# A change to a kernel

A Trainium2 kernel in raw Bass. Each change is traced through the code before it is run; then its result is given, and at the end why.

## The inputs

From the reference program:

~~~python
D_MODEL = 2048
BATCH = 1
SEQ = 256
DEPTH = 1
HEAD_DIM = 128
N_HEADS_TOTAL = D_MODEL // HEAD_DIM
N_HEADS_A = N_HEADS_TOTAL // 2
N_HEADS_B = N_HEADS_TOTAL - N_HEADS_A
DIFF_QK_DIM = HEAD_DIM // 2
WIDTH_A = N_HEADS_A * HEAD_DIM
WIDTH_B = N_HEADS_B * HEAD_DIM
MIX_WIDTH = WIDTH_A + WIDTH_B
IN_PROJ_WIDTH = 3 * WIDTH_A + 3 * WIDTH_B
DILATED_PATTERNS = ((128, 1), (512, 4), (2048, 16))
D_FF = -(-8 * D_MODEL // (3 * 256)) * 256
ROPE_THETA = 10000.0
RMS_EPS = 1e-6
Q_BLOCK = 128
MLSTM_HEADS = 8
MLSTM_QK_DIM = 128
MLSTM_V_DIM = 256
MLSTM_QK_WIDTH = MLSTM_HEADS * MLSTM_QK_DIM
MLSTM_V_WIDTH = MLSTM_HEADS * MLSTM_V_DIM
CHUNK = 64
CONV_WIDTH = D_MODEL
CONV_GROUPS = 16
CONV_K = 3
EPS = 1e-6
SPLIT_WIDTHS = (
    MLSTM_QK_WIDTH, MLSTM_QK_WIDTH,
    MLSTM_V_WIDTH, MLSTM_V_WIDTH, MLSTM_V_WIDTH,
    MLSTM_HEADS, MLSTM_HEADS,
    CONV_WIDTH, CONV_WIDTH, CONV_WIDTH, CONV_WIDTH,
    D_MODEL, D_MODEL,
)
IN_WIDTH = sum(SPLIT_WIDTHS)
def setup_inputs(seed=0):
    out = dict(first_inputs(seed))
    for name, value in second_inputs(seed + 1).items():
        if name != "x":
            out[name + "_2"] = value
    return out
def setup_inputs(seed=0):
    import zlib
    import numpy as np
    out = dict(_drawn_inputs(seed))
    spreads = {}
    factors = {'g_pre_attn': 3.55,
     'g_out_a': 4.558,
     'lambda_q1': 4.378,
     'lambda_k1': 8.0,
     'lambda_q2': 200.0,
     'g_subln_b': 6.363,
     'g_post_attn': 3.449,
     'g_pre_ffn': 2.77,
     'g_post_ffn': 3.972,
     'norm1_w_2': 6.491,
     'b_ada_2': 5.319,
     'headnorm_w_2': 200.0,
     'lambda_k2': 3.005}
    for name, (base, spread) in spreads.items():
        noise = np.random.default_rng([zlib.crc32(name.encode()), seed]).standard_normal(out[name].shape)
        drawn = base * np.exp(spread * noise) if base else spread * noise
        out[name] = __import__('jax').numpy.asarray(drawn.astype(out[name].dtype))
    for name, factor in factors.items():
        out[name] = (out[name] * factor).astype(out[name].dtype)
    return out
~~~

## The kernel

This version passes the check below. Parts that the changes do not touch are left out, as marked.

~~~python
import math
from collections import namedtuple
from contextlib import ExitStack
import numpy as np
import concourse.bass as bass
from concourse import mybir
F32 = mybir.dt.float32
F32R = mybir.dt.float32r
I32 = mybir.dt.int32
ALU = mybir.AluOpType
ACT = mybir.ActivationFunctionType
AX = mybir.AxisListType
RADD = bass.bass_isa.ReduceOp.add
P = 128
D = 2048
S = 256
NT = S // P
NK = D // P
HD = 128
NH = 8
QKD = 64
# ... lines 22 to 29 left out
LAMBDA_INIT = 0.8 - 0.6 * math.exp(0.0)
EPS = 1e-6
BIG = 1e30
SQUARES_BOUND = 3.4028235e38 / 256
RAWS = 4
HLS = 4
# ... lines 36 to 53 left out
EARLY = 3
# ... lines 55 to 57 left out
SUMS = [1, 2, 3, 4, 5, 6, 7, 9, 11, 12]
# ... lines 59 to 117 left out
class Section:
    def __init__(self, plan, name, body, n_iter, groups=0, per_slot_dmas=1):
        self.name, self.body, self.n_iter, self.groups = name, body, n_iter, groups
        self.n_chunks = len(body)
        self.n_halves = 2 * sum(kind == "W" for kind, *_ in body)
        self.n_ada = sum(kind == "A" for kind, *_ in body) // 8
        assert self.n_chunks % RAWS == 0 and self.n_halves % HLS == 0
        self.chunk0, self.half0, self.ada0, self.group0 = plan.chunks, plan.halves, plan.ada, plan.groups
        self.items, half, ada = [], 0, 0
# ... lines 127 to 138 left out
        self.before = list(plan.last)
# ... lines 140 to 146 left out
        plan.last = [self.freed(self.items[j], n - 1) for j in range(self.n_chunks - RAWS, self.n_chunks)]
# ... lines 148 to 151 left out
    def half(self, i, off):
        return self.half0 + i * self.n_halves + off
# ... lines 154 to 166 left out
class Plan:
    def __init__(self):
        self.chunks = self.halves = self.ada = self.groups = 0
        self.landed = [0] * RAWS
        self.last = [None] * RAWS
def first_body():
# ... lines 173 to 179 stand in the diff
            body.append(("A",))
    return body
def ffn_body():
    body = []
# ... lines 184 to 188 left out
def make_plan():
    plan = Plan()
    secs = {}
    def add(name, *a, **k):
        secs[name] = Section(plan, name, *a, **k)
# ... lines 194 to 204 left out
def build(nc, x, c, positions, w_ada, b_ada, g_pre_attn, w_in, g_out_a, lambda_q1, lambda_k1, lambda_q2,
# ... lines 206 to 208 left out
    secs = make_plan()
    ctx = ExitStack()
    with ctx:
# ... lines 212 to 216 left out
        PS = ctx.enter_context(nc.psum_tensor("PS", [P, 8, 512], F32))
        RAW = sb("RAW", [P, RAWS, 2048])
        HI = sb("HI", [P, HLS, 1024], F32R)
        LO = sb("LO", [P, HLS, 1024], F32R)
        XH = sb("XH", [P, NK, S], F32R)
        XL = sb("XL", [P, NK, S], F32R)
        X = sb("X", [P, NT, D])
        IDENT = sb("IDENT", [P, P])
        COL = sb("COL", [P, P])
        COL2 = COL[:, 96:114]
        CACT = sb("CACT", [P, 2, NK])
        MODT = sb("MODT", [64, P])
        SHB = sb("SHB", [P, 64])
        SCALE = sb("SCALE", [P, NK])
        MIXC = sb("MIXC", [P, 2])
# ... lines 232 to 234 left out
        SMALL = sb("SMALL", [P, 224])
        WIFH = sb("WIFH", [P, NK, 16], F32R)
        WIFL = sb("WIFL", [P, NK, 16], F32R)
        POSI = sb("POSI", [P, NT], I32)
# ... lines 239 to 241 left out
        POSF, RSTD, SQ, MEANSQ, ROOT = (SMALL[:, n:n + 2] for n in (0, 2, 4, 6, 8))
        LDOT, LEXP, LAM = SMALL[:, 10:12], SMALL[:, 12:14], SMALL[:, 14:15]
        MCOL = SMALL[:, 16:48].rearrange("p (g u h) -> p g u h", g=2, u=NT)
        MSQ, MROOT = SMALL[:, 48:64], SMALL[:, 64:80]
        HSQ, HROOT = SMALL[:, 80:112], SMALL[:, 112:144]
        DEN_A, DEN_B = SMALL[:, 144:145], SMALL[:, 145:146]
        NEG = lambda sc, n=1: SMALL[:, 146 + sc % 8:146 + sc % 8 + n]
        DEN = lambda sc, n=1: SMALL[:, 154 + sc % 8:154 + sc % 8 + n]
# ... lines 250 to 254 left out
        def region(at, *shape):
            n = int(np.prod(shape))
            assert at + n <= RF, (at, shape)
            v = R[:, at:at + n]
            if len(shape) == 2:
                return v.rearrange("p (a b) -> p a b", a=shape[0])
            if len(shape) == 3:
                return v.rearrange("p (a b c) -> p a b c", a=shape[0], b=shape[1])
            return v
        XN = region(0, NT, D)
        HT = region(4096, 4, 2 * S)
        JUNK = region(6144, 2048)
# ... lines 267 to 270 left out
        INV = region(17024, 96)
        LAMV = region(17120, 4, 64)
        LAMJ = region(17376, 64)
        VO = region(0, NT, 2048)
# ... lines 275 to 280 left out
        GGA = region(10240, 2048)
# ... lines 282 to 289 left out
        COS = region(20224, NT, 96)
        SIN = region(20416, NT, 96)
        OCB = region(20608, 2, HD)
# ... lines 293 to 300 stand in the diff
        V2 = region(4096, NT, 2048)
        YT = region(8192, NK, S)
# ... lines 303 to 316 left out
        GG2 = region(4096, 2048)
        G2 = region(6144, 1024)
# ... lines 319 to 327 stand in the diff
            head_ms head_root mix_rstd mix_ready mix_t mtb_ready part_out wo_sq wo_out y0_ready rows_in
            gg_in gg_ready post_done
            f_silu f_ready f_t xs_hi xs_lo m_in wif_hi wif_lo if_done if_ready if_t neg_f soft_f
# ... lines 331 to 342 left out
            def link(ins):
                count[0] += 1
                ins.then_inc(which, 1)
                eng.wait_ge(which, count[0])
# ... lines 347 to 349 left out
        FIRST_W = [it for it in secs["first"].items if it["kind"] == "W"]
# ... lines 351 to 358 left out
        def bank_of(g):
            return 2 * (g % 2)
# ... lines 361 to 368 left out
        def _(sp):
# ... lines 370 to 388 left out
            def stream(name):
                sec = secs[name]
                def emit(i):
                    for it in sec.items:
                        freed = sec.slot_free(i, it)
                        k = it["what"][0] + 4 * i
                        src = wides[name][bass.ds(now(k * P), P), :]
                        value = now(freed[1])
                        wait(sp, s.lo_ready if freed[0] == "W" else s.ada_step, value)
# ... lines 398 to 411 stand in the diff
                    g, k, _, _ = first_half(2 * n)
                    w, at, k = w_in[0], W_IN_COLS[g], 2 * k
# ... lines 414 to 451 left out
        def _(pool):
# ... lines 453 to 469 left out
            def gate_rows(a, bias, gain, GG, G1):
                for hf in range(2):
                    at = (a - ADA_BY_PE + hf) * 1024
                    cols = slice(hf * 1024, (hf + 1) * 1024)
# ... lines 474 to 495 left out
            for n, v in enumerate((g_pre_attn[0], g_pre_ffn[0], norm1_w_2[0])):
                pool.dma_start(VT[16 * n:16 * n + 16, :], v.rearrange("(t p) -> t p", p=P)).then_inc(s.small_in, 16)
            pool.dma_start(VT[48:96, :], conv_w_2[0].rearrange("j (t p) -> (j t) p", p=P)).then_inc(s.small_in, 16)
            pool.dma_start(VT[96:112, :], headnorm_w_2[0].rearrange("(t p) -> t p", p=P)).then_inc(s.small_in, 16)
            pool.dma_start(VT[112:113, :], g_out_a).then_inc(s.small_in, 16)
# ... lines 501 to 508 stand in the diff
            pool.dma_start(MASKB, k_mask_b).then_inc(s.mask_in, 16)
            pool.wait_ge(s.qk_t, 16)
            pool.dma_start(G_ROW, g_post_attn.to_broadcast([P, D])).then_inc(s.rows_in, 16)
            pool.wait_ge(s.s_done, 24)
            pool.dma_start(B_ROW, b_ada[:, 4096:6144].to_broadcast([P, D])).then_inc(s.rows_in, 16)
            for a in range(ADA_BY_PE, 16):
                reduce_ada(a)
# ... lines 516 to 524 stand in the diff
                .then_inc(s.m_in, 16)
            pool.dma_start(B_IF, b_in_2[0:1, GATES_AT:GATES_AT + 16].to_broadcast([P, 16])).then_inc(s.m_in, 16)
            pool.wait_ge(s.ha_t, 4)
            gate_rows(16, b_ada_2[:, 4096:6144], None, GG2, G2)
            pool.wait_ge(s.gg_ready, 2)
            pool.dma_start(NORMF, normf_w_2[None, :].to_broadcast([P, D])).then_inc(s.normf_in, 16)
        @block.scalar
        def _(act):
            link = chain(act, s.act_chain)
            def hi_half(sec, i, it, hf):
                h = sec.half(i, it["half"] + hf)
                if hf == 0:
                    act.wait_ge(landed[it["slot"]], sec.landed(i, it))
                wait(act, s.half_used, h + 1 - HLS)
                act.activation(HI[:, (it["half"] + hf) % HLS, :], RAW[:, it["slot"], hf * 1024:(hf + 1) * 1024],
                               ACT.Copy).then_inc(s.hi_ready, 1)
            def group_evac(g):
                q, sec = g % 2, secs["ffn"]
                act.wait_ge(s.half_used, sec.half(0, 16 * (g + 1)))
                wait(act, s.f_t, g - 1)
                act.activation(FG[:, q, :].rearrange("p (u n) -> p u n", u=NT),
                               PS[:, 4 * q:4 * q + 4:2, :], ACT.Silu).then_inc(s.f_silu, 1)
            def f_chunks(g):
                q = g % 2
                act.wait_ge(s.f_t, g + 1)
                act.activation(FT[:, 4 * g:4 * g + 4, :],
                               PS[:, 4 * q:4 * q + 2, :].rearrange("p b (k t) -> p (b k) t", t=S),
                               ACT.Copy).then_inc(s.group_out, 1)
            def stream(name):
                sec = secs[name]
# ... lines 555 to 566 stand in the diff
                    if u:
                        act.wait_ge(s.sq_done, squares.done)
                    squares.done += 1
                    act.activation(junk, src_of(u), ACT.Square, accum_out=SQ[:, u:u + 1]).then_inc(s.sq_done, 1)
            squares.done = 0
            def root(v):
                act.wait_ge(s.ms_ready, v + 1)
                act.activation(ROOT, MEANSQ, ACT.Sqrt).then_inc(s.root_ready, 1)
            def root_table():
                act.activation(SMALL[:, 174:175], ONES[:, 0:1], ACT.Sqrt)
            def row_norm(v, ready):
                sec = secs["ffn" if v == 2 else "second"]
                later = [it for it in sec.items if it["kind"] == "W"]
# ... lines 580 to 591 stand in the diff
            def modulate(t, n, at):
# ... lines 593 to 601 left out
                act.activation(XH[:, 2 * n:2 * n + 2, :], HT[:, n % 4, :].rearrange("p (k t) -> p k t", t=S), ACT.Copy)\
# ... lines 603 to 608 stand in the diff
            act.wait_ge(s.rstd_ready, 1)
            act.activation(XN[:, 0, :], X[:, 0, :], ACT.Copy, scale=RSTD[:, 0:1])
            act.activation(XN[:, 1, :], X[:, 1, :], ACT.Copy, scale=RSTD[:, 1:2]).then_inc(s.rows_normed, 1)
            for b in range(4):
# ... lines 613 to 622 stand in the diff
                if n == 0:
# ... lines 624 to 626 left out
                act.activation(XH[:, 2 * n:2 * n + 2, :], XT[:, 2 * n:2 * n + 2, :], ACT.Copy).then_inc(s.xh_ready, 1)
# ... lines 628 to 637 left out
            def unit_exps(e):
                nk = P * (unit(e)[1] + 1)
                act.wait_ge(s.neg_ready, e + 1)
                for sc in (2 * e, 2 * e + 1):
                    act.activation(PX[:, sc % 4, 0:nk], PX[:, sc % 4, 0:nk], ACT.Exp, bias=NEG(sc), scale=-1.0,
                                   accum_out=DEN(sc)).then_inc(s.exp_done, 1)
# ... lines 644 to 659 left out
            def unit_square(e):
                head, u = unit(e)
                act.wait_ge(s.oc_ready, e + 1)
                act.activation(OCB[:, e % 2, :], OCB[:, e % 2, :], ACT.Square, scale=1.0 / 16,
                               accum_out=HSQ[:, 16 * u + NH + head:16 * u + NH + head + 1]).then_inc(s.ssq_done, 1)
            def dilated_exps(i):
                act.wait_ge(s.neg_ready, 16 + i + 1)
                for u in range(NT):
                    sc, nk = 32 + 2 * i + u, P * (u + 1)
                    act.activation(PX[:, sc % 4, 0:nk], PX[:, sc % 4, 0:nk], ACT.Exp, bias=NEG(sc), scale=-1.0,
                                   accum_out=DEN(sc)).then_inc(s.exp_done, 1)
# ... lines 671 to 706 left out
            def mixa_hi(b):
                act.wait_ge(s.half_used, 88 + 2 * b + 2)
                act.wait_ge(s.mix_t, 5 + b)
                act.activation(XH[:, 4 * b:4 * b + 4, :], PS[:, 4:6, :].rearrange("p b (k t) -> p (b k) t", t=S), ACT.Copy,
                               scale=MIXC[:, 0:1]).then_inc(s.xh_ready, 1)
            def part_evac():
# ... lines 713 to 723 stand in the diff
                    qk_evac(*part)
# ... lines 725 to 771 left out
            act.wait_ge(s.mixc_ready, 1)
            act.wait_ge(s.xt_out, 4)
# ... lines 774 to 788 stand in the diff
                modulate(0, n, 32)
            sec = secs["ffn"]
            for it in sec.items:
# ... lines 792 to 794 left out
                for hf in range(2):
# ... lines 796 to 798 left out
                    if h >= 4:
                        hi_half(sec, 0, it, hf)
                    at = h % 16
                    if g and at == 3:
# ... lines 803 to 814 stand in the diff
            def soft_f():
                act.wait_ge(s.neg_f, 1)
                link(act.activation(ROW0, ROW0, ACT.Exp))
# ... lines 818 to 914 left out
            for h in range(HALVES_2 + EVAC):
# ... lines 916 to 922 left out
                if h == 8 * OUT_2:
                    root_table()
                beside(h)
# ... lines 926 to 949 stand in the diff
                for kk in range(4):
                    for u in range(NT):
# ... lines 952 to 983 stand in the diff
                emit(sec.n_iter - 1, True)
            def turn(src):
# ... lines 986 to 1010 left out
            used = [0, 0]
# ... lines 1012 to 1014 left out
            def ada_sum(a, hf):
# ... lines 1016 to 1135 left out
            for h in range(sec.n_halves):
                if h < 96:
                    g, n, start, stop = first_half(h)
                    bank = first_bank(g)
# ... lines 1140 to 1147 left out
                else:
                    g, k = W_OUT_CHUNKS[(h - 96) // 2]
                    n = 2 * k + h % 2
                    bank = 2 if h // 4 in (25, 27, 29) else 0
# ... lines 1152 to 1159 left out
                        pe.wait_ge(s.part_out, 1)
                    if h in (108, 110):
# ... lines 1162 to 1174 stand in the diff
                    continue
                g, k = it["what"]
                q = g % 2
                for hf in range(2):
                    h = it["half"] + hf
                    if k + hf == 0:
# ... lines 1181 to 1187 stand in the diff
                        f_turn(g - 1)
                    if g == 10 and k + hf == 13:
# ... lines 1190 to 1203 stand in the diff
                for k in (2 * pair, 2 * pair + 1):
                    for u in range(NT):
                        rows = slice(u * P, (u + 1) * P)
# ... lines 1207 to 1309 left out
        def _(dve):
# ... lines 1311 to 1314 left out
                dve.tensor_tensor(LO[:, slot, :], RAW[:, it["slot"], hf * 1024:(hf + 1) * 1024],
                                  HI[:, slot, :].bitcast(F32), ALU.subtract).then_inc(s.lo_ready, 1)
# ... lines 1317 to 1347 left out
            def gated(g):
                q = g % 2
                dve.wait_ge(s.f_silu, g + 1)
                v = FG[:, q, :].rearrange("p (u n) -> p u n", u=NT)
                dve.tensor_tensor(v, v, PS[:, 4 * q + 1:4 * q + 4:2, :], ALU.mult).then_inc(s.f_ready, 1)
            def stream(name):
                sec = secs[name]
                def emit(i):
                    for it in sec.items:
                        kk = it["what"][0]
                        k = 4 * i + kk
                        dve.wait_ge(s.xs_hi, k + 1)
# ... lines 1360 to 1365 stand in the diff
                dve.wait_ge(s.sq_done, squares)
# ... lines 1367 to 1376 stand in the diff
                dve.wait_ge(s.mod_ready, n + 4)
            def turned_low(t, n):
                pair = slice(2 * n, 2 * n + 2)
                dve.wait_ge(s.xh_ready, TURNED[t] + n + 1)
                dve.tensor_tensor(XL[:, pair, :], HT[:, n % 4, :].rearrange("p (k t) -> p k t", t=S), XH[:, pair, :].bitcast(F32),
                                  ALU.subtract).then_inc(s.x_ready, 1)
            def rows_and_first_halves(v, squares, t):
# ... lines 1384 to 1411 stand in the diff
                for quarter, dst in ((0.0, SIN), (0.25, COS)):
                    link(dve.tensor_scalar(ANK, ANG, 1.0 / (2 * math.pi), quarter, ALU.mult, ALU.add))
                    link(dve.tensor_scalar(ANK, ANK, ROUND, None, ALU.add))
                    link(dve.tensor_scalar(ANK, ANK, -ROUND, None, ALU.add))
                    link(dve.scalar_tensor_tensor(out=dst, in0=ANK, scalar=-TWO_PI_1, in1=ANG, op0=ALU.mult, op1=ALU.add))
                    for part in (TWO_PI_2, TWO_PI_3):
                        link(dve.scalar_tensor_tensor(out=dst, in0=ANK, scalar=-part, in1=dst, op0=ALU.mult, op1=ALU.add))
# ... lines 1419 to 1424 stand in the diff
            def first_scale(q):
                tiles = slice(4 * q, 4 * q + 4)
                dve.wait_ge(s.ada_sum, SUMS[q])
                v = SHB[:, 0:32].rearrange("p (s k) -> p s k", s=2)[:, :, tiles]
                dve.tensor_tensor(v, v, PS[:, 7, 0:8].rearrange("p (s k) -> p s k", s=2), ALU.add).then_inc(s.ada_out, 1)
                dve.wait_ge(s.ada_out, q + 1)
# ... lines 1431 to 1448 left out
            def rope(i):
# ... lines 1450 to 1454 left out
                half, tab = (QKD // 2, 64) if i < 4 else (HD // 2, 0)
# ... lines 1456 to 1534 left out
            def out_gain(n, g):
# ... lines 1536 to 1541 stand in the diff
                else:
                    dve.tensor_tensor(VO[:, :, cols], PS[:, bank:bank + 2, :], gain, ALU.mult).then_inc(s.wo_out, 1)
            def out_first_group():
                dve.wait_ge(s.half_used, 120)
                dve.wait_ge(s.part_out, 1)
                dve.tensor_tensor(VO[:, :, 0:512], PS[:, 2:4, :], PART, ALU.add).then_inc(s.y0_ready, 1)
            def beside_first(h):
# ... lines 1549 to 1592 left out
                if h == 123:
# ... lines 1594 to 1608 stand in the diff
                    if h < 8 * EARLY and h % (2 * EARLY) < 2:
# ... lines 1610 to 1612 left out
                    split_half(sec, 0, it, hf)
# ... lines 1614 to 1640 stand in the diff
                    ada_chunk(sec, it)
                    continue
                g = it["what"][0]
                for hf in range(2):
# ... lines 1645 to 1649 left out
                    if g and h % 16 == 5:
                        gated(g - 1)
            dve.wait_ge(s.mod_t, 1)
# ... lines 1653 to 1663 stand in the diff
                dve.wait_ge(s.if_done, 1)
                dve.tensor_tensor(GATE_T, PS[:, 4:6, 0:16], B_IF.unsqueeze(1).to_broadcast([P, NT, 16]), ALU.add)\
# ... lines 1666 to 1888 left out
~~~

## The check

Each version is built for the chip and then run in the instruction-level simulator with its race detector on. The run must end, and the outputs must be finite and agree with the reference within bounds. A version can fail by a data race, a semaphore race, a deadlock, NaN or inf, wrong values, a read of memory that it has not written, or a refusal by the build. The simulator fills memory that was never written with NaN and refuses most reads of bytes that still belong to an earlier tile.

## Change 1, to the kernel above

~~~diff
--- before.py
+++ after.py
@@ -173,7 +173,7 @@
     body = [("A",)] * 8
     for q in range(1, 4):
         for g in range(EARLY):
-            body += [("A",)] * (3, 3, 2)[g] + [("W", EARLY * (q - 1) + g)]
+            body += [("A",)] * (1, 3, 4)[g] + [("W", EARLY * (q - 1) + g)]
     for c in range(9, 64):
         body.append(("W", c))
         if c in ADA_BEHIND:
@@ -293,8 +293,7 @@
         OCA = [region(14336 + 256 * n, NT, HD) for n in range(4)]
         GG = region(17024, 2048)
         G1 = region(19072, 1024)
-        POSTT = region(0, 2048)
-        POSTJ = region(2048, 2048)
+        YG = region(0, NT, D)
         FT = region(0, NKF, S)
         FG = region(11264, 2, 1024)
         QK2 = region(0, NT, 2048)
@@ -319,9 +318,10 @@
         NORMF = region(6144, 2048)
         POST2 = region(0, 2, NT, 512)
         JUNK2 = region(8192, 512)
+        SQP = SMALL[:, 170:174].rearrange("p (u n) -> p u n", u=NT)
         SQ2 = SMALL[:, 176:184].rearrange("p (u i) -> p u i", u=NT)
-        names = """small_in c_in c_t x_in cols_t cols_ready mixc_ready cact_ready attn_in mask_in cs_done lam_ready
-            ada_step ada_sum ada_out acc_reduced sum_out mod_in mod_t mod_ready hi_ready lo_ready half_used group_out
+        names = """small_in c_in c_t x_in cols_t cols_ready mixc_ready cact_ready attn_in pos_in mask_in cs_done lam_ready
+            ada_step ada_sum ada_out acc_reduced sum_out mod_in mod_t mod_ready first_rows hi_ready lo_ready half_used group_out
             sq_done ms_ready root_ready rstd_ready rows_normed src_t xt_out pair_t pair_out xh_ready x_ready
             act_chain dve_chain pool_chain qk_out v_out qk_ready
             qk_t qt_ready s_done neg_ready exp_done t_ready scaled attn_ready r_ready pt_t pt_ready pv_done o_done oc_ready ssq_done
@@ -398,14 +398,17 @@
                         sp.dma_start(RAW[:, it["slot"], :], src).then_inc(landed[it["slot"]], 16)
                 looped(sp, sec, emit)
             sp.dma_start(IDENT[:], k_ident).then_inc(s.c_in, 16)
+            sp.dma_start(POSI[:], positions[0].rearrange("(u p) -> p u", p=P)).then_inc(s.pos_in, 16)
+            sp.dma_start(INV, k_inv.to_broadcast([P, 96])).then_inc(s.pos_in, 16)
             for n, v in enumerate((c[0], c_2[0])):
                 sp.dma_start(CT[16 * n:16 * n + 16, :], v.rearrange("(t p) -> t p", p=P)).then_inc(s.c_in, 16)
-            sp.dma_start(X[:], x[0].rearrange("(u p) d -> p u d", p=P)).then_inc(s.x_in, 16)
             sec = secs["first"]
             for it in sec.items:
                 slot_wait(sec, it)
                 if it["kind"] == "A":
                     ada_dma(sec, it)
+                    if it["j"] == 0:
+                        sp.dma_start(X[:], x[0].rearrange("(u p) d -> p u d", p=P)).then_inc(s.x_in, 16)
                     continue
                 n = it["what"][0]
                 if n < 48:
@@ -501,8 +504,6 @@
             pool.dma_start(VT[113:114, :], g_subln_b).then_inc(s.small_in, 16)
             pool.dma_start(MODT[0:32, :], b_ada[0, 0:4096].rearrange("(t p) -> t p", p=P)).then_inc(s.small_in, 16)
             pool.dma_start(MODT[32:64, :], b_ada[0, 6144:10240].rearrange("(t p) -> t p", p=P)).then_inc(s.small_in, 16)
-            pool.dma_start(POSI[:], positions[0].rearrange("(u p) -> p u", p=P)).then_inc(s.attn_in, 16)
-            pool.dma_start(INV, k_inv.to_broadcast([P, 96])).then_inc(s.attn_in, 16)
             for n, v in enumerate((lambda_q1, lambda_k1, lambda_q2, lambda_k2)):
                 pool.dma_start(LAMV[:, n, :], v.to_broadcast([P, QKD])).then_inc(s.attn_in, 16)
             pool.dma_start(MASKA, k_mask_a).then_inc(s.mask_in, 16)
@@ -516,9 +517,9 @@
             load_modulation(12, b_ada_2[0, 0:4096])
             reduce_ada(16)
             reduce_ada(17)
-            pool.wait_ge(s.post_done, 2)
+            pool.wait_ge(s.post_done, 4)
             gate_rows(10, b_ada[:, 10240:12288], g_post_ffn, GG, G1)
-            pool.wait_ge(s.post_done, 4)
+            pool.wait_ge(s.post_done, 8)
             pool.dma_start(MASKM, k_mask_m).then_inc(s.m_in, 16)
             pool.dma_start(SEL[0:MH, :, :], k_sel).then_inc(s.m_in, 16)
             pool.dma_start(WIF, w_in_2[0, :, GATES_AT:GATES_AT + 16].rearrange("(k p) n -> p k n", p=P))\
@@ -555,12 +556,24 @@
                 def emit(i):
                     first = isinstance(i, int) and i == 0
                     for it in sec.items:
-                        k = 4 * i + it["what"][0]
-                        act.wait_ge(s.half_used, sec.half0 if first else sec.half(i, it["half"]) - 6)
-                        act.activation(XH[:, it["what"][0], :], FT[:, bass.ds(k, 1), :].rearrange("p a t -> p (a t)"),
+                        kk = it["what"][0]
+                        k = 4 * i + kk
+                        if first:
+                            act.wait_ge(s.half_used, secs["ffn"].half(0, 160 + kk + 1))
+                            act.wait_ge(s.group_out, 1)
+                        else:
+                            act.wait_ge(s.half_used, sec.half(i, it["half"]) - 6)
+                            act.wait_ge(s.group_out, 11)
+                        act.activation(XH[:, kk, :], FT[:, bass.ds(k, 1), :].rearrange("p a t -> p (a t)"),
                                        ACT.Copy).then_inc(s.xs_hi, 1)
                         for hf in range(2):
+                            if first and kk == 1 and hf == 1:
+                                group_evac(10)
                             hi_half(sec, i, it, hf)
+                        if first and kk == 1:
+                            f_chunks(10)
+                        if first and kk == 3:
+                            root_table()
                 looped(act, sec, emit)
             def squares(src_of, junk):
                 for u in range(NT):
@@ -580,12 +593,13 @@
                 hi_half(sec, 0, later[0], 0)
                 hi_half(sec, 0, later[0], 1)
                 act.wait_ge(s.ms_ready, v)
-                for u in range(NT):
-                    act.wait_ge(s.post_done, ready + u + 1)
-                    if u:
-                        act.wait_ge(s.sq_done, squares.done)
+                for n in range(4):
+                    act.wait_ge(s.post_done, ready + n + 1)
+                    if n > 1:
+                        act.wait_ge(s.sq_done, squares.done - 1)
                     squares.done += 1
-                    act.activation(JUNK, X[:, u, :], ACT.Square, accum_out=SQ[:, u:u + 1]).then_inc(s.sq_done, 1)
+                    u, cols = n // 2, slice(1024 * (n % 2), 1024 * (n % 2) + 1024)
+                    act.activation(JUNK[:, cols], X[:, u, cols], ACT.Square, accum_out=SQP[:, u, n % 2:n % 2 + 1]).then_inc(s.sq_done, 1)
                 root(v)
                 hi_half(sec, 0, later[1], 0)
                 hi_half(sec, 0, later[1], 1)
@@ -603,6 +617,8 @@
                    .then_inc(s.xh_ready, 1)
             act.wait_ge(s.c_t, 1)
             act.activation(CACT[:].rearrange("p a k -> p (a k)"), PS[:, 0, 0:32], ACT.Silu).then_inc(s.cact_ready, 1)
+            act.wait_ge(s.dve_chain, 1)
+            root_table()
             act.wait_ge(s.x_in, 16)
             squares(lambda u: X[:, u, :], JUNKX)
             root(0)
@@ -613,10 +629,11 @@
                 act.wait_ge(s.src_t, b + 1)
                 act.activation(XT[:, 4 * b:4 * b + 4, :], PS[:, 2 * b:2 * b + 2, :].rearrange("p b (k t) -> p (b k) t", t=S),
                                ACT.Copy).then_inc(s.xt_out, 1)
-            act.wait_ge(s.lam_ready, 1)
-            act.activation(SIN, SIN, ACT.Sin).then_inc(s.cs_done, 1)
-            act.activation(COS, COS, ACT.Sin).then_inc(s.cs_done, 1)
-            act.activation(LEXP, LDOT, ACT.Exp).then_inc(s.cs_done, 1)
+            def tables():
+                act.wait_ge(s.lam_ready, 1)
+                act.activation(SIN, SIN, ACT.Sin).then_inc(s.cs_done, 1)
+                act.activation(COS, COS, ACT.Sin).then_inc(s.cs_done, 1)
+                act.activation(LEXP, LDOT, ACT.Exp).then_inc(s.cs_done, 1)
             sec = secs["first"]
             def x_pair(n):
                 act.wait_ge(s.mod_ready, n // 2 + 1)
@@ -713,11 +730,14 @@
                 act.wait_ge(s.half_used, 100)
                 act.activation(PART, PS[:, 0:2, :], ACT.Copy).then_inc(s.part_out, 1)
             def out_squares(n, g, src, used):
-                act.wait_ge(s.half_used, used)
                 if g == 0:
                     act.wait_ge(s.y0_ready, 1)
                 wait(act, s.wo_sq, 2 * n)
                 for u in range(NT):
+                    if g == 3 and u == 0:
+                        act.wait_ge(s.first_rows, 1)
+                    else:
+                        act.wait_ge(s.half_used, used)
                     act.activation(JUNKW[:, u, :], src[:, u, :], ACT.Square, accum_out=SQG[:, u, g:g + 1]).then_inc(s.wo_sq, 1)
             def beside_first(h):
                 if (part := qk_turn_at(h, 4)) is not None:
@@ -774,15 +794,27 @@
             for h in range(sec.n_halves + 4):
                 if 96 <= h < 100:
                     mixb_hi(h - 96)
+                if h == 0:
+                    hi_half(sec, 0, FIRST_W[0], 0)
+                    hi_half(sec, 0, FIRST_W[0], 1)
                 if h < 8 * EARLY and h % (2 * EARLY) < 2:
                     x_pair(first_half(h)[1])
-                if h < sec.n_halves:
+                if 2 <= h < sec.n_halves:
                     hi_half(sec, 0, FIRST_W[h // 2], h % 2)
+                if h == 5:
+                    tables()
                 beside_first(h)
             root(1)
             def post(v, sec):
-                act.wait_ge(s.half_used, sec.half(sec.n_iter, 0))
-                squares(lambda u: PS[:, 4 * u:4 * u + 4, :].rearrange("p c n -> p (c n)"), POSTJ)
+                for u in range(NT):
+                    if u:
+                        act.wait_ge(s.half_used, sec.half(sec.n_iter, 0))
+                        act.wait_ge(s.sq_done, squares.done)
+                    else:
+                        act.wait_ge(s.first_rows, 2)
+                    squares.done += 1
+                    act.activation(JUNK, PS[:, 4 * u:4 * u + 4, :].rearrange("p c n -> p (c n)"), ACT.Square,
+                                   accum_out=SQ[:, u:u + 1]).then_inc(s.sq_done, 1)
                 root(v)
             row_norm(2, 0)
             for n in range(4):
@@ -803,12 +835,9 @@
                         group_evac(g - 1)
                     if g and at == 13:
                         f_chunks(g - 1)
-            group_evac(10)
-            f_chunks(10)
-            root_table()
             stream("down")
             post(3, secs["down"])
-            row_norm(4, 2)
+            row_norm(4, 4)
             for n in range(4):
                 modulate(1, n, 0)
             sec = secs["second"]
@@ -926,24 +955,20 @@
             root(5)
         @block.tensor
         def _(pe):
-            def products(ready, slot, slot_k, bank_of, first, last):
+            def products(ready, slot, slot_k, bank_of, first, last, rows=range(NT)):
                 pe.wait_ge(s.hi_ready, ready)
-                for u in range(NT):
-                    rows = slice(u * P, (u + 1) * P)
-                    xh, xl = XH[:, slot_k, rows], XL[:, slot_k, rows]
+                for u in rows:
+                    xh, xl = (v[:, slot_k, u * P:(u + 1) * P] for v in (XH, XL))
+                    for x in (xh, xl):
+                        for cc in range(2):
+                            pe.matmul(PS[:, bank_of(u, cc), :], x, HI[:, slot, cc * 512:(cc + 1) * 512],
+                                      start=first and x is xh, stop=False)
+                pe.wait_ge(s.lo_ready, ready)
+                for u in rows:
                     for cc in range(2):
-                        cols, o = slice(cc * 512, (cc + 1) * 512), PS[:, bank_of(u, cc), :]
-                        pe.matmul(o, xh, HI[:, slot, cols], start=first, stop=False)
-                    for cc in range(2):
-                        cols, o = slice(cc * 512, (cc + 1) * 512), PS[:, bank_of(u, cc), :]
-                        pe.matmul(o, xl, HI[:, slot, cols], start=False, stop=False)
-                pe.wait_ge(s.lo_ready, ready)
-                for u in range(NT):
-                    rows = slice(u * P, (u + 1) * P)
-                    for cc in range(2):
-                        cols, o = slice(cc * 512, (cc + 1) * 512), PS[:, bank_of(u, cc), :]
-                        m = pe.matmul(o, XH[:, slot_k, rows], LO[:, slot, cols], start=False, stop=last)
-                m.then_inc(s.half_used, 1)
+                        m = pe.matmul(PS[:, bank_of(u, cc), :], XH[:, slot_k, u * P:(u + 1) * P],
+                                      LO[:, slot, cc * 512:(cc + 1) * 512], start=False, stop=last)
+                return m
             def f_turn(g):
                 q = g % 2
                 pe.wait_ge(s.f_ready, g + 1)
@@ -952,32 +977,56 @@
                         m = pe.transpose(PS[:, 4 * q + kk // 2, (kk % 2) * S + u * P:(kk % 2) * S + (u + 1) * P],
                                          FG[:, q, u * 512 + kk * P:u * 512 + (kk + 1) * P], IDENT[:])
                 m.then_inc(s.f_t, 1)
-            def narrow(sec, h, n, bank, start, stop):
+            def narrow(sec, h, n, bank, start, stop, us=range(NT)):
                 pe.wait_ge(s.hi_ready, sec.half(0, h) + 1)
                 for kk in range(2):
                     hi = HI[:, h % HLS, kk * 512:(kk + 1) * 512]
-                    for u in range(NT):
+                    for u in us:
                         rows = slice(u * P, (u + 1) * P)
                         pe.matmul(PS[:, bank + u, :], XH[:, 2 * n + kk, rows], hi, start=start and kk == 0, stop=False)
                         pe.matmul(PS[:, bank + u, :], XL[:, 2 * n + kk, rows], hi, start=False, stop=False)
                 pe.wait_ge(s.lo_ready, sec.half(0, h) + 1)
                 for kk in range(2):
                     lo = LO[:, h % HLS, kk * 512:(kk + 1) * 512]
-                    for u in range(NT):
+                    for u in us:
                         m = pe.matmul(PS[:, bank + u, :], XH[:, 2 * n + kk, u * P:(u + 1) * P], lo, start=False,
                                       stop=stop and kk == 1)
-                m.then_inc(s.half_used, 1)
+                if 1 in us:
+                    m.then_inc(s.half_used, 1)
+                return m
             def stream(name):
                 sec = secs[name]
                 def emit(i, last_pass=False):
                     first = isinstance(i, int) and i == 0
-                    for it in sec.items:
+                    if first:
+                        for k in range(2):
+                            pe.wait_ge(s.xs_lo, k + 1)
+                            for hf in range(2):
+                                products(sec.half(0, 2 * k + hf) + 1, 2 * k + hf, k, lambda u, cc: 4 * u + 2 * hf + cc, k == 0, False, (1,))
+                            if k == 0:
+                                f_turn(10)
+                        pe.wait_ge(s.group_out, 11)
+                        for k in range(2):
+                            for hf in range(2):
+                                products(sec.half(0, 2 * k + hf) + 1, 2 * k + hf, k, lambda u, cc: 4 * u + 2 * hf + cc, k == 0, False, (0,))\
+                                    .then_inc(s.half_used, 1)
+                    for it in sec.items[2 if first else 0:]:
                         k = it["what"][0]
+                        pe.wait_ge(s.xs_lo, 4 * i + k + 1)
+                        if last_pass and k == 3:
+                            for u in range(NT):
+                                for hf in range(2):
+                                    h = it["half"] + hf
+                                    m = products(sec.half(i, h) + 1, h % HLS, k, lambda u, cc: 4 * u + 2 * hf + cc, False, True, (u,))
+                                    if u == 1:
+                                        m.then_inc(s.half_used, 1)
+                                if u == 0:
+                                    m.then_inc(s.first_rows, 1)
+                            continue
                         for hf in range(2):
                             h = it["half"] + hf
-                            if hf == 0:
-                                pe.wait_ge(s.xs_lo, 4 * i + k + 1)
-                            products(sec.half(i, h) + 1, h % HLS, k, lambda u, cc: 4 * u + 2 * hf + cc, k == 0 and first, k == 3 and last_pass)
+                            products(sec.half(i, h) + 1, h % HLS, k, lambda u, cc: 4 * u + 2 * hf + cc, False, k == 3 and last_pass)\
+                                .then_inc(s.half_used, 1)
                 emit(0)
                 with pe.Fori(1, sec.n_iter - 1) as i:
                     emit(i)
@@ -1162,13 +1211,17 @@
                         pe.wait_ge(s.x_ready, 13 if h == 108 else 14)
                     if h in (116, 120):
                         pe.wait_ge(s.wo_out, 1 if h == 116 else 2)
-                narrow(sec, h, n, bank, start, stop)
+                if h == sec.n_halves - 2:
+                    narrow(sec, h, n, bank, start, stop, (0,))
+                    narrow(sec, h + 1, n + 1, bank, False, True, (0,)).then_inc(s.first_rows, 1)
+                narrow(sec, h, n, bank, start, stop, (1,) if h >= sec.n_halves - 2 else range(NT))
                 beside_first(h)
             pe.wait_ge(s.ada_out, SUMS[-1])
-            pe.wait_ge(s.wo_out, 4)
-            pe.wait_ge(s.rows_normed, 2)
+            pe.wait_ge(s.wo_out, 5)
             for n in range(4):
+                pe.wait_ge(s.rows_normed, 2 + (n > 0))
                 turn_pair(0, n)
+            pe.wait_ge(s.rows_normed, 4)
             sec = secs["ffn"]
             for it in sec.items:
                 if it["kind"] != "W":
@@ -1181,7 +1234,8 @@
                         wait(pe, s.group_out, g - 1)
                     if h < 16 and h % 2 == 0:
                         pe.wait_ge(s.x_ready, TURNED[0] + h // 2 + 1)
-                    products(sec.half(0, h) + 1, h % HLS, k + hf, lambda u, cc: 4 * q + 2 * u + cc, k + hf == 0, k + hf == NK - 1)
+                    products(sec.half(0, h) + 1, h % HLS, k + hf, lambda u, cc: 4 * q + 2 * u + cc, k + hf == 0, k + hf == NK - 1)\
+                        .then_inc(s.half_used, 1)
                     if h in (1, 3, 5, 7):
                         turn_pair(0, 4 + h // 2)
                     if k + hf == 9 and g:
@@ -1190,14 +1244,14 @@
                         pe.wait_ge(s.mod_in, 32)
                         pe.wait_ge(s.f_ready, 10)
                         pe.transpose(PS[:, 6, 0:64], MODT[:, :], IDENT[0:64, 0:64]).then_inc(s.mod_t, 1)
-            f_turn(10)
-            pe.wait_ge(s.group_out, 11)
+            pe.wait_ge(s.group_out, 10)
             pe.wait_ge(s.mod_ready, 6)
             stream("down")
-            pe.wait_ge(s.post_done, 4)
-            pe.wait_ge(s.rows_normed, 3)
+            pe.wait_ge(s.post_done, 8)
             for n in range(4):
+                pe.wait_ge(s.rows_normed, 5 + (n > 0))
                 turn_pair(1, n)
+            pe.wait_ge(s.rows_normed, 7)
             sec = secs["second"]
             def gate_columns(pair):
                 pe.wait_ge(s.wif_lo, 1)
@@ -1360,6 +1414,8 @@
                         dve.tensor_tensor(XL[:, kk, :], FT[:, bass.ds(k, 1), :].rearrange("p a t -> p (a t)"),
                                           XH[:, kk, :].bitcast(F32), ALU.subtract).then_inc(s.xs_lo, 1)
                         for hf in range(2):
+                            if isinstance(i, int) and i == 0 and kk == 1 and hf == 1:
+                                gated(10)
                             split_half(sec, i, it, hf)
                 looped(dve, sec, emit)
             def rstd(v, squares):
@@ -1367,10 +1423,19 @@
                 dve.tensor_scalar(MEANSQ, SQ, 1.0 / D, EPS, ALU.mult, ALU.add).then_inc(s.ms_ready, 1)
                 dve.wait_ge(s.root_ready, v + 1)
                 link(dve.reciprocal(RSTD, ROOT))
-            def normed_rows(v, squares):
-                rstd(v, squares)
-                dve.tensor_scalar(XN[:, 0, :], X[:, 0, :], RSTD[:, 0:1], None, ALU.mult)
-                dve.tensor_scalar(XN[:, 1, :], X[:, 1, :], RSTD[:, 1:2], None, ALU.mult).then_inc(s.rows_normed, 1)
+            def normed_rows(cols):
+                for u in range(NT):
+                    m = dve.tensor_scalar(XN[:, u, cols], X[:, u, cols], RSTD[:, u:u + 1], None, ALU.mult)
+                m.then_inc(s.rows_normed, 1)
+            def residual_rows():
+                for n in range(4):
+                    u, cols = n // 2, slice(1024 * (n % 2), 1024 * (n % 2) + 1024)
+                    src = VO if residual_rows.done == 0 else YG
+                    dve.scalar_tensor_tensor(out=X[:, u, cols], in0=src[:, u, cols], scalar=RSTD[:, u:u + 1], in1=X[:, u, cols],
+                                             op0=ALU.mult, op1=ALU.add).then_inc(s.post_done, 1)
+                residual_rows.done += 4
+                dve.wait_ge(s.post_done, residual_rows.done)
+            residual_rows.done = 0
             def modulation(n, at):
                 dve.scalar_tensor_tensor(out=SCALE[:], in0=SHB[:, at:at + 16], scalar=1.0, in1=COL[:, 16 * n:16 * n + 16],
                                          op0=ALU.add, op1=ALU.mult).then_inc(s.mod_ready, 1)
@@ -1384,28 +1449,35 @@
                 later = [it for it in secs["second" if t else "ffn"].items if it["kind"] == "W"]
                 sec = secs["second" if t else "ffn"]
                 split_half(sec, 0, later[0], 0)
-                normed_rows(v, squares)
+                dve.wait_ge(s.sq_done, squares)
+                link(dve.tensor_reduce(SQ, SQP, AX.X, ALU.add))
+                rstd(v, squares)
+                normed_rows(slice(0, 256))
+                normed_rows(slice(256, 1024))
                 split_half(sec, 0, later[0], 1)
+                turned_low(t, 0)
+                normed_rows(slice(1024, 2048))
                 split_half(sec, 0, later[1], 0)
-                turned_low(t, 0)
                 split_half(sec, 0, later[1], 1)
                 for n in range(1, 4):
                     turned_low(t, n)
             link(dve.memset(ONES[:], 1.0))
-            dve.wait_ge(s.cols_t, 2)
-            dve.tensor_copy(COL[:, 0:114], PS[:, 1, 0:114]).then_inc(s.cols_ready, 1)
-            dve.tensor_copy(SHB[:], PS[:, 2, 0:64]).then_inc(s.cols_ready, 1)
-            dve.wait_ge(s.cols_ready, 2)
-            dve.tensor_copy(MIXC[:, 0:1], COL2[:, 16:17])
-            dve.tensor_scalar(MIXC[:, 1:2], COL2[:, 17:18], 1.0 - LAMBDA_INIT, None, ALU.mult).then_inc(s.mixc_ready, 1)
-            dve.wait_ge(s.sq_done, 2)
-            dve.tensor_scalar(MEANSQ, SQ, 1.0 / D, EPS, ALU.mult, ALU.add).then_inc(s.ms_ready, 1)
-            dve.wait_ge(s.root_ready, 1)
-            dve.reciprocal(RSTD, ROOT).then_inc(s.rstd_ready, 1)
             dve.wait_ge(s.cact_ready, 1)
             sec = secs["first"]
+            def first_columns():
+                dve.wait_ge(s.cols_t, 2)
+                dve.tensor_copy(COL[:, 0:114], PS[:, 1, 0:114]).then_inc(s.cols_ready, 1)
+                dve.tensor_copy(SHB[:], PS[:, 2, 0:64]).then_inc(s.cols_ready, 1)
+                dve.wait_ge(s.cols_ready, 2)
+                dve.tensor_copy(MIXC[:, 0:1], COL2[:, 16:17])
+                dve.tensor_scalar(MIXC[:, 1:2], COL2[:, 17:18], 1.0 - LAMBDA_INIT, None, ALU.mult).then_inc(s.mixc_ready, 1)
+            def first_rstd():
+                dve.wait_ge(s.sq_done, 2)
+                dve.tensor_scalar(MEANSQ, SQ, 1.0 / D, EPS, ALU.mult, ALU.add).then_inc(s.ms_ready, 1)
+                dve.wait_ge(s.root_ready, 1)
+                dve.reciprocal(RSTD, ROOT).then_inc(s.rstd_ready, 1)
             def angles():
-                dve.wait_ge(s.attn_in, 96)
+                dve.wait_ge(s.pos_in, 32)
                 link(dve.tensor_copy(POSF, POSI[:]))
                 for u in range(NT):
                     link(dve.tensor_scalar(ANG[:, u, :], INV, POSF[:, u:u + 1], None, ALU.mult))
@@ -1419,6 +1491,8 @@
                     if quarter:
                         link(dve.tensor_scalar(dst, dst, math.pi / 2, None, ALU.add))
                     link(dve.tensor_scalar(dst, dst, 3.1415925, -3.1415925, ALU.min, ALU.max))
+            def lambdas():
+                dve.wait_ge(s.attn_in, 64)
                 link(dve.tensor_tensor_reduce(LAMJ, LAMV[:, 0, :], LAMV[:, 1, :], 1.0, 0.0, ALU.mult, ALU.add, LDOT[:, 0:1]))
                 dve.tensor_tensor_reduce(LAMJ, LAMV[:, 2, :], LAMV[:, 3, :], 1.0, 0.0, ALU.mult, ALU.add, LDOT[:, 1:2])\
                    .then_inc(s.lam_ready, 1)
@@ -1536,6 +1610,15 @@
                 cols = slice(512 * g, 512 * g + 512)
                 gain = GGA[:, cols].unsqueeze(1).to_broadcast([P, NT, 512])
                 bank = 2 if g == 1 else 0
+                if g == 3:
+                    for u in range(NT):
+                        if u:
+                            dve.wait_ge(s.half_used, 128)
+                        else:
+                            dve.wait_ge(s.first_rows, 1)
+                        dve.tensor_tensor(VO[:, u, cols], PS[:, bank + u, :], GGA[:, cols], ALU.mult).then_inc(s.wo_out, 1)
+                    dve.wait_ge(s.wo_sq, 2 * n + 2)
+                    return
                 dve.wait_ge(s.wo_sq, 2 * n + 2)
                 if g == 0:
                     dve.tensor_tensor(VO[:, :, cols], VO[:, :, cols], gain, ALU.mult).then_inc(s.wo_out, 1)
@@ -1594,15 +1677,24 @@
                     out_first_group()
                 if h == 125:
                     out_gain(2, 0)
+                if h == 129:
+                    dve.wait_ge(s.ada_out, SUMS[-1])
+                    dve.wait_ge(s.xh_ready, 8)
+                    modulation(1, 48)
                 if h == 132:
                     out_gain(3, 3)
             for it in sec.items:
                 if it["kind"] == "A":
                     ada_chunk(sec, it)
+                    if it["j"] == 0:
+                        angles()
+                        first_columns()
+                    if it["j"] == 1:
+                        first_rstd()
                     if it["j"] == 8:
                         first_scale(0)
-                    if it["j"] == 9:
-                        angles()
+                    if it["j"] == 12:
+                        lambdas()
                     continue
                 for hf in range(2):
                     h = it["half"] + hf
@@ -1614,27 +1706,13 @@
                     beside_first(h)
             for h in range(sec.n_halves, sec.n_halves + 5):
                 beside_first(h)
-            def residual(n):
-                dve.wait_ge(s.gg_ready, n)
-                for u in range(NT):
-                    y = PS[:, 4 * u:4 * u + 4, :].rearrange("p c n -> p (c n)")
-                    link(dve.scalar_tensor_tensor(out=POSTT, in0=y, scalar=RSTD[:, u:u + 1], in1=GG,
-                                                  op0=ALU.mult, op1=ALU.mult))
-                    dve.tensor_tensor(X[:, u, :], X[:, u, :], POSTT, ALU.add).then_inc(s.post_done, 1)
-                    dve.wait_ge(s.post_done, 2 * n + u + 1)
-            dve.wait_ge(s.ada_out, SUMS[-1])
-            dve.wait_ge(s.xh_ready, 8)
-            modulation(1, 48)
-            dve.wait_ge(s.wo_out, 4)
+            dve.wait_ge(s.wo_out, 5)
             link(dve.tensor_reduce(SQ, SQG, AX.X, ALU.add))
             dve.tensor_scalar(MEANSQ, SQ, 1.0 / D, EPS, ALU.mult, ALU.add).then_inc(s.ms_ready, 1)
             dve.wait_ge(s.root_ready, 2)
             link(dve.reciprocal(RSTD, ROOT))
-            for u in range(NT):
-                dve.scalar_tensor_tensor(out=X[:, u, :], in0=VO[:, u, :], scalar=RSTD[:, u:u + 1], in1=X[:, u, :],
-                                         op0=ALU.mult, op1=ALU.add).then_inc(s.post_done, 1)
-            dve.wait_ge(s.post_done, 2)
-            rows_and_first_halves(2, 4, 0)
+            residual_rows()
+            rows_and_first_halves(2, 6, 0)
             sec = secs["ffn"]
             for it in sec.items:
                 if it["kind"] == "A":
@@ -1653,11 +1731,19 @@
             link(dve.tensor_copy(SHB[:], PS[:, 6, 0:64]))
             link(dve.tensor_tensor(SHB[:, 0:32], SHB[:, 0:32], SHB[:, 32:64], ALU.add))
             modulation(2, 16)
-            gated(10)
             stream("down")
-            rstd(3, 6)
-            residual(1)
-            rows_and_first_halves(4, 8, 1)
+            dve.wait_ge(s.gg_ready, 1)
+            for u in range(NT):
+                if u:
+                    dve.wait_ge(s.half_used, secs["down"].half(secs["down"].n_iter, 0))
+                else:
+                    dve.wait_ge(s.first_rows, 2)
+                m = dve.tensor_tensor(YG[:, u, :], PS[:, 4 * u:4 * u + 4, :].rearrange("p c n -> p (c n)"), GG, ALU.mult)
+            m.then_inc(s.wo_out, 1)
+            dve.wait_ge(s.wo_out, 6)
+            rstd(3, 8)
+            residual_rows()
+            rows_and_first_halves(4, 12, 1)
             sec = secs["second"]
             def add_gate_bias():
                 dve.wait_ge(s.m_in, 64)
~~~

### Trace

1. Hunks in order.
- `first_body`: A chunks per quarter go from (3,3,2) to (1,3,4).
- `POSTT`/`POSTJ` are replaced by `YG`, region 0..4096. `SQP` is added at SMALL 170:174, with semaphores `pos_in` and `first_rows`.
- SP: POSI and INV loads move here, and the X load follows A j=0.
- Pool: the POSI and INV loads go, and `post_done` waits become 4 and 8.
- ACT: the down stream absorbs group 10. `row_norm` uses four half-row squares. `tables()` moves to h=5, W0 is split before `x_pair`, and `out_squares` g=3 and `post` work by row tile.
- PE: `products` and `narrow` take row subsets, with reordered first and last down passes and the last two wout halves split. `rows_normed` waits change.
- DVE: `angles`, `first_columns`, `first_rstd` and `lambdas` move. `residual_rows` is new, `out_gain` g=3 goes by row tile, and the `YG` multiply is new.

2. Body counts. Each quarter has 1+3+4 = 8 A chunks, as 3+3+2 did, so `n_chunks % RAWS` keeps its value. The order becomes A0..A8, W0, A9..A11, W1, A12..A15, W2. Could ACT `tables()` at h=5 deadlock with DVE? DVE runs `lambdas()` after A11, before W1. A11 is chunk 12, slot 0, freed by chunk 8, an A chunk. ACT has already issued the hi halves of W0 that DVE needs. Closed.

3. Startup. DVE A0 needs `cact_ready`, which ACT gives before it waits for X. `angles` waits for `pos_in` 32, from two DMAs of 16. `attn_in` now has four DMAs, and the wait is 64. `first_rstd` follows A1, while ACT is at `root(0)` and needs nothing from later ada chunks. ACT's `root_table` reads ONES after `dve_chain` 1, the memset. The regions of ANG and ANK are left out, so nothing is concluded about them.

4. `sq_done`. The first norm gives 2, `row_norm(2)` four more to 6, `post` 8, and `row_norm(4)` 12. DVE waits for 2, 6, 8, 12. JUNK reuse: n=2 rewrites columns 0:1024 and waits for base+1, n=0's square. n=3 waits for base+2. Closed by `squares.done - 1`.

5. `rows_normed`. ACT gives 1; DVE gives 2 (columns 0:256), 3 (to 1024), 4. PE pair 0 waits for 2, pairs 1..3 for 3, and later pairs run after 4. The second round uses 5, 6, 7. DVE waits in `turned_low(t, 0)` before normalising 1024:2048; PE pair 0 needs only the first 256 columns, so no cycle forms.

6. Down, first pass. PE needs banks 4..7 for u=1, freed by `group_out` 10 and, for bank 6, also by `mod_ready` 6. ACT prepares halves 0, 1, 2 and then `group_evac(10)`, with `half_used` at all 176 ffn halves. DVE splits 0, 1, 2, then runs `gated(10)` after `f_silu` 11. PE issues k=0 on u=1, then `f_turn(10)` on `f_ready` 11, writing banks 0 and 1. ACT makes half 3 and then `f_chunks(10)`. PE does k=1 on u=1, waits for `group_out` 11, then does u=0 with `start` at k=0 and increments `half_used`. ACT half 4 needs base+1 and gets it. XH[kk] waits for ffn half 160+kk+1, its last reader. No cycle, and every bank is started once.

7. Down, middle and last passes. In pass 1, k=0 waits for half0+8-6 = half0+2, the last use of XH[0]. In the last pass k=3 runs u=0 over both halves, raises `first_rows` to 2, then runs u=1 with two `half_used` increments. The first value of `first_rows` comes at h=126 of the first section. There the u=0 part of halves 126 and 127 runs early, and half 127's `hi` needs `half_used` 124. The visible lines hold nothing that blocks it.

8. YG, 0..4096, covers FT chunks 0..15, and JUNK covers chunks 24..31. `first_rows` 2 follows `xs_lo` for the last chunk, so ACT and DVE reads of those chunks are complete. Closed.

9. Does anything order ACT and DVE on banks 0..3 after down? ACT `post`, u=0: `act.wait_ge(s.first_rows, 2)`, then Square of `PS[:, 4 * u:4 * u + 4, :]`, banks 0..3. DVE, u=0: `dve.wait_ge(s.first_rows, 2)` and `dve.wait_ge(s.gg_ready, 1)`, then a multiply reading the same banks. DVE's wait on `sq_done` 8 stands inside `rstd(3, 8)`, after both multiplies. ACT never waits for `wo_out` 6 before its squares. Both full 128-partition reads can therefore run together. Banks 4..7 repeat this under the same `half_used` value. The removed `residual` read PSUM only after `rstd(3, 6)` had waited for the squares.

10. Does a read beside a read count? The Trainium skill's PSUM page says ScalarE read with VectorE read on one bank and quadrant raises `PSUM_COLLISION` and can return wrong data. So the pair is a bank conflict, though no byte is written by either.

11. The wout g=3 tail has the same shape. `out_gain` now reads `PS[:, bank + u, :]` after `first_rows` 1, with `wo_sq` waited only afterwards. ACT's `out_squares` waits for `first_rows` 1 too. The caller that passes `src` is left out; if it is PSUM banks 0..1, this pair collides earlier. Formerly `dve.wait_ge(s.wo_sq, 2 * n + 2)` stood before the read.

12. `wo_out`: 3 increments, then 2 make 5, and YG makes 6, matching the waits. `post_done` 4 and 8 match `residual_rows`. VO and XN share bytes, and the closing `post_done` wait separates them. SQP columns 170..173 lie clear of 174; any use in omitted lines is not judged.

13. Forecast: counts, slots and cycles close. The remaining fault is the unordered ACT and DVE access to the same PSUM banks, at the end of down and probably in the wout tail. It would be reported as a bank conflict, class B. The doubt is whether the detector counts two reads; if it does not, the printed lines show no other failure.

Verdict before the run: it fails with a data race (chance of passing: 50 in 100).

### Result

The version failed with a data race.

~~~text
PsumBankConflict: PSUM bank conflict (core 0): Activation READ(PS) and the earlier DVE READ(PS) both use PSUM bank 0, partitions 0-31, and nothing orders them: the earlier instruction is DVE instruction #598 and engine Activation is only synchronized with DVE instructions through #595.
Prior Instruction I-17425 : DVE TensorTensor wait:S[first_rows]>=1 out=[dt.float32@R_set+1536:[[20880, 128], [1, 512]]] in=[dt.float32@PS_set:[[4096, 128], [1, 512]], dt.float32@R_set+11776:[[20880, 128], [1, 512]]] op=AluOpType.mult  update:S[wo_out]++1
Current Instruction I-2268 : ACT Activation wait:S[first_rows]>=1 out=[dt.float32@R_set+14336:[[20880, 128], [1, 512]], dt.float32@SMALL_set+51:[[224, 128], [1, 1]]] in=[dt.float32@PS_set:[[4096, 128], [1, 512]], 0, 1, 0] func=ActivationFunctionType.Square  update:S[wo_sq]++1
~~~

## Trying a fix

Step 11 found it: the ACT Square and DVE TensorTensor both wait `first_rows` >= 1 and read bank 0; ACT knows DVE only through #595, not #598. `wo_sq` must precede each multiply; step 9's down tail needs `sq_done` likewise.

~~~diff
--- before.py
+++ after.py
@@ -1617,6 +1617,6 @@
                         else:
                             dve.wait_ge(s.first_rows, 1)
+                        dve.wait_ge(s.wo_sq, 2 * n + u + 1)
                         dve.tensor_tensor(VO[:, u, cols], PS[:, bank + u, :], GGA[:, cols], ALU.mult).then_inc(s.wo_out, 1)
-                    dve.wait_ge(s.wo_sq, 2 * n + 2)
                     return
                 dve.wait_ge(s.wo_sq, 2 * n + 2)
@@ -1739,4 +1739,5 @@
                 else:
                     dve.wait_ge(s.first_rows, 2)
+                dve.wait_ge(s.sq_done, 7 + u)
                 m = dve.tensor_tensor(YG[:, u, :], PS[:, 4 * u:4 * u + 4, :].rearrange("p c n -> p (c n)"), GG, ALU.mult)
             m.then_inc(s.wo_out, 1)
~~~

ACT squares raise `wo_sq` to 7 and 8, then `sq_done` to 7 and 8, so each multiply follows the square on its own banks. ACT awaits neither multiply before these squares, so no cycle forms, and no total changes. The row split stays. The doubt is what the first error hid: the `SQP` columns against left-out lines, and the reordered down passes, which had not been checked to the end. Chance of passing: 77 in 100.

The patched version passed the check.

The run confirms that the patched version ends with no reported race and agrees with the reference; it was not run on a chip. The patch cures the wout pair. The `sq_done` hunk at the end of down was not tested alone, and no failing run reached that pair. Each multiply gives up its overlap with ACT's square of the same row tile. The split by row tile stays, and with it the early start on the first tile.

## Why change 1 failed

The deciding rule is in the Trainium skill's PSUM page: two engines on one bank and quadrant collide, reads against reads included. Before the change, `dve.wait_ge(s.wo_sq, 2 * n + 2)` stood ahead of the wout read, and `rstd(3, 6)` ahead of the read in `residual`. That page measured error status 1004 and mostly wrong data for colliding readers, so on a chip the results would be at risk whenever the reads overlap.

The trace in hindsight. The forecast was right. Step 11 rested on a left-out caller for `src`; the message settles that it is PSUM bank 0. Step 13 put the end of down first and called the wout tail probable; the wout pair is met first and stopped the run. Its doubt whether the detector counts two reads is settled: the message says READ against READ.

The recounts that decide hold: `sq_done` 2, 6, 8, 12 in step 4, and `wo_out` 5 and 6 in step 12. The patched version keeps these totals and orders the down pair through `sq_done` 7 and 8. The down passes of steps 6 and 7 were not reached by the failing run; the patch leaves them unchanged, and the patched version ran to its end.

To carry over. When a change starts a PSUM consumer earlier by waiting on the producer's new semaphore, check whether another engine reads or writes the same bank and quadrant with nothing to order the two, and whether the wait that kept them apart now comes after the access.
